# A change to a kernel

A Trainium2 kernel in Tile. Each change is traced through the code before it is run; then its result is given, and at the end why.

## The inputs

From the reference program:

~~~python
D_MODEL = 1024
BATCH = 1
SEQ = 1024
DEPTH = 1
CHUNK = 64
Q_BLOCK = 128
HEAD_DIM = 64
FOX_HEADS = 8
SB_HEADS = 8
FOX_WIDTH = FOX_HEADS * HEAD_DIM
SB_WIDTH = SB_HEADS * HEAD_DIM
MIX_WIDTH = FOX_WIDTH + SB_WIDTH
IN_SPLITS = (FOX_WIDTH, FOX_WIDTH, FOX_WIDTH, FOX_WIDTH, FOX_HEADS,
             SB_WIDTH, SB_WIDTH, SB_WIDTH, SB_WIDTH)
IN_WIDTH = 4 * FOX_WIDTH + FOX_HEADS + 4 * SB_WIDTH
DEEPNORM_ALPHA = (2.0 * DEPTH) ** 0.25
DEEPNORM_BETA = (8.0 * DEPTH) ** -0.25
LN_EPS = 1e-5
kernel_name = "hybrid_fox_stickbreaking_deepnorm_adaln"
_drawn_inputs = setup_inputs
def setup_inputs(seed: int = 0) -> dict:
    key = jax.random.key(seed)
    ks = jax.random.split(key, 16)
    x = jax.random.normal(ks[0], (BATCH, SEQ, D_MODEL), jnp.float32)
    c = jax.random.normal(ks[1], (BATCH, D_MODEL), jnp.float32)
    w_ada = jax.random.normal(ks[2], (DEPTH, D_MODEL, 3 * D_MODEL), jnp.float32) * (0.5 * D_MODEL ** -0.5)
    b_ada = 0.02 * jax.random.normal(ks[3], (DEPTH, 3 * D_MODEL), jnp.float32)
    col_scale = []
    for idx, w in enumerate(IN_SPLITS):
        is_value = idx in (2, 6)
        col_scale.append(jnp.full((w,), DEEPNORM_BETA if is_value else 1.0, jnp.float32))
    col_scale = jnp.concatenate(col_scale)
    w_in = jax.random.normal(ks[4], (DEPTH, D_MODEL, IN_WIDTH), jnp.float32) * (D_MODEL ** -0.5) * col_scale
    b_f = 2.0 + 0.5 * jax.random.normal(ks[5], (DEPTH, FOX_HEADS), jnp.float32)
    w_out = jax.random.normal(ks[6], (DEPTH, MIX_WIDTH, D_MODEL), jnp.float32) * (MIX_WIDTH ** -0.5) * DEEPNORM_BETA
    ln_g = 1.0 + 0.02 * jax.random.normal(ks[7], (DEPTH, D_MODEL), jnp.float32)
    ln_b = 0.02 * jax.random.normal(ks[8], (DEPTH, D_MODEL), jnp.float32)
    return {"x": x, "c": c, "w_ada": w_ada, "b_ada": b_ada, "w_in": w_in, "b_f": b_f,
            "w_out": w_out, "ln_g": ln_g, "ln_b": ln_b}
def setup_inputs(seed=0):
    import zlib
    import numpy as np
    out = dict(_drawn_inputs(seed))
    spreads = {}
    factors = {'b_ada': 8.0, 'b_f': 64.0, 'ln_g': 8.19, 'ln_b': 8.56}
    for name, (base, spread) in spreads.items():
        noise = np.random.default_rng([zlib.crc32(name.encode()), seed]).standard_normal(out[name].shape)
        drawn = base * np.exp(spread * noise) if base else spread * noise
        out[name] = __import__('jax').numpy.asarray(drawn.astype(out[name].dtype))
    for name, factor in factors.items():
        out[name] = (out[name] * factor).astype(out[name].dtype)
    return out
~~~

## The kernel

This version passes the check below.

~~~python
from contextlib import ExitStack
import concourse.bass as bass
import concourse.tile as tile
from concourse import mybir
from concourse.masks import make_identity
from concourse._compat import with_exitstack
F32 = mybir.dt.float32
F32R = mybir.dt.float32r
AF = mybir.ActivationFunctionType
ALU = mybir.AluOpType
P = 128
SEQ = 1024
D = 1024
NB = 8
NPAIR = 8
HD = 64
EPS = 1e-5
ALPHA = 2.0 ** 0.25
SCALE = HD ** -0.5
MASKED = -1.0e30
BIG = 3.0e38
@with_exitstack
def tile_hybrid_layer(
    ctx: ExitStack,
    tc: tile.TileContext,
    x: bass.AP,
    c_t: bass.AP,
    b_ss: bass.AP,
    b_gate: bass.AP,
    w_ss: bass.AP,
    w_gate: bass.AP,
    w_qkg: bass.AP,
    w_v0: bass.AP,
    w_v: bass.AP,
    b_f: bass.AP,
    w_out: bass.AP,
    ln_g: bass.AP,
    ln_b: bass.AP,
    out: bass.AP,
):
    nc = tc.nc
    cp = ctx.enter_context(tc.tile_pool(name="const", bufs=1))
    sb = ctx.enter_context(tc.tile_pool(name="sb", bufs=1))
    ps = ctx.enter_context(tc.tile_pool(name="ps", bufs=1, space=bass.MemoryType.PSUM))
    dr = ctx.enter_context(tc.tile_pool(name="dr", bufs=1, space=bass.MemoryType.DRAM))
    def big(tag, bufs, name, dt=F32, shape=None):
        return sb.tile(shape or [P, 1024], dt, tag=tag, bufs=bufs, name=name)
    def att_tile(name, dt=F32):
        return big("att", 5, name, dt)
    def pt_tile(which, name, dt=F32R, shape=None):
        return big("pth" if which == 0 else "ptl", 3, name, dt, shape)
    def acc_tile(name):
        return ps.tile([P, 512], F32, tag="acc", bufs=2, name=name)
    def t_tile(name):
        return ps.tile([P, 512], F32, tag="T", bufs=2, name=name)
    def s_tile(name):
        return ps.tile([P, 2, 512], F32, tag="S", bufs=2, name=name)
    ident = cp.tile([P, P], F32, tag="ident", name="ident")
    make_identity(nc, ident)
    tri = cp.tile([P, P], F32, tag="tri", name="tri")
    nc.gpsimd.memset(tri, 1.0)
    nc.gpsimd.affine_select(out=tri, in_=tri, pattern=[[1, P]], base=0,
                            channel_multiplier=-1, compare_op=ALU.is_ge, fill=0.0)
    ones = cp.tile([P, P], F32, tag="ones", name="ones")
    nc.gpsimd.memset(ones, 1.0)
    mhalf = cp.tile([P, 1], F32, tag="mhalf", name="mhalf")
    nc.gpsimd.memset(mhalf, -0.5)
    y_dr = dr.tile([NPAIR, P, SEQ], F32, tag="y_dr", name="y_dr")
    f_dr = dr.tile([8, SEQ], F32, tag="f_dr", name="f_dr")
    def load_w(key, src, n):
        r = sb.tile([P, 528], F32, tag="wraw", bufs=2, name=f"wr_{key}")
        nc.sync.dma_start(r[:, :n], src)
        return r
    def split_w(key, r, n):
        hi = sb.tile([P, 528], F32R, tag="whi", bufs=5, name=f"wh_{key}")
        lo = sb.tile([P, 528], F32R, tag="wlo", bufs=5, name=f"wl_{key}")
        nc.gpsimd.tensor_scalar(hi[:, :n], r[:, :n], 1.0, 1.0, op0=ALU.mult, op1=ALU.mult)
        nc.gpsimd.tensor_tensor(lo[:, :n], r[:, :n], hi.bitcast(F32)[:, :n], op=ALU.subtract)
        return hi, lo
    def fetch_half(p, m, h):
        r = load_w(f"{p}_{m}_{h}", w_qkg[p, m, h], 512)
        return split_w(f"{p}_{m}_{h}", r, 512)
    def fetch_m(p, m):
        return [fetch_half(p, m, h) for h in range(2)]
    wss_sb = []
    def load_ss(kb):
        t = sb.tile([P, NB, 256], F32, tag="v", bufs=3, name=f"wss_{kb}")
        nc.sync.dma_start(t, w_ss[kb])
        wss_sb.append(t)
    c_sb = cp.tile([P, NB], F32, tag="c_sb", name="c_sb")
    nc.sync.dma_start(c_sb, c_t)
    load_ss(0)
    xt = []
    def load_x(t):
        xi = att_tile(f"x_{t}") if t < 5 else pt_tile(0, f"x_{t}", F32)
        nc.sync.dma_start(xi, x[t * P:(t + 1) * P, :])
        xt.append(xi)
    for t in range(4):
        load_x(t)
    bss_sb = cp.tile([P, NB, 2], F32, tag="bss", name="bss_sb")
    nc.sync.dma_start(bss_sb, b_ss)
    M0 = (2, 0, 1)
    tiles0 = {m: [fetch_half(0, m, 0)] for m in M0[:2]}
    for t in range(4, NB):
        load_x(t)
    tiles0[1] = [fetch_half(0, 1, 0)]
    load_ss(1)
    load_ss(2)
    bf_sb = cp.tile([P, 8], F32, tag="bf", name="bf_sb")
    nc.sync.dma_start(bf_sb, b_f.to_broadcast([P, 8]))
    cm = cp.tile([P, NB], F32, tag="cm", name="cm")
    sc = cp.tile([P, NB], F32, tag="sc", name="sc")
    nc.scalar.activation(cm, c_sb, AF.Tanh, scale=0.5)
    nc.vector.scalar_tensor_tensor(sc, cm, 1.0, c_sb, op0=ALU.add, op1=ALU.mult)
    nc.vector.tensor_scalar(sc, sc, 0.5, None, op0=ALU.mult)
    def ln_stats(src, name):
        st = sb.tile([P, 2, 6], F32, tag="st", bufs=3, name=f"st_{name}")
        nc.vector.bn_stats(st[:, 0, :], src[:, 0:512])
        nc.vector.bn_stats(st[:, 1, :], src[:, 512:1024])
        mv = sb.tile([P, 2], F32, tag="mv", bufs=3, name=f"mv_{name}")
        nc.vector.bn_aggr(mv, st)
        rs = sb.tile([P, 2], F32, tag="rs", bufs=3, name=f"rs_{name}")
        nc.vector.tensor_scalar_add(rs[:, 0:1], mv[:, 1:2], EPS)
        nc.gpsimd.tensor_tensor(rs[:, 0:1], rs[:, 0:1], mhalf, op=ALU.pow)
        return mv, rs
    u_hi = [big(f"u{kb}", 1, f"uh_{kb}", F32R) for kb in range(NB)]
    u_lo = [big(f"v{kb}", 1, f"ul_{kb}", F32R) for kb in range(NB)]
    modc = cp.tile([P, NB, 2], F32, tag="modc", name="modc")
    def norm_x(t):
        mv, rs = ln_stats(xt[t], f"a{t}")
        nc.gpsimd.tensor_scalar(rs[:, 1:2], mv[:, 0:1], rs[:, 0:1], -1.0, op0=ALU.mult, op1=ALU.mult)
        nc.scalar.activation(xt[t], xt[t], AF.Identity, scale=rs[:, 0:1], bias=rs[:, 1:2])
    def mod_columns(kb):
        w = wss_sb[kb]
        mp = t_tile(f"mp_{kb}")
        if kb == 0:
            for s in range(2):
                for kt in range(NB):
                    nc.tensor.matmul(mp[:, s:s + 1], w[:, kt, s * P:(s + 1) * P], sc[:, kt:kt + 1],
                                     start=(kt == 0), stop=(kt == NB - 1))
        else:
            acc = sb.tile([P, 256], F32, tag="tm", bufs=2, name=f"macc_{kb}")
            nc.vector.tensor_scalar(acc, w[:, 0, :], sc[:, 0:1], None, op0=ALU.mult)
            for kt in range(1, NB):
                nc.vector.scalar_tensor_tensor(acc, w[:, kt, :], sc[:, kt:kt + 1], acc,
                                               op0=ALU.mult, op1=ALU.add)
            for s in range(2):
                nc.tensor.matmul(mp[:, s:s + 1], acc[:, s * P:(s + 1) * P], ones[:, 0:1],
                                 start=True, stop=True)
        nc.vector.tensor_tensor(modc[:, kb, :], mp[:, 0:2], bss_sb[:, kb, :], op=ALU.add)
        nc.vector.tensor_scalar_add(modc[:, kb, 0:1], modc[:, kb, 0:1], 1.0)
    u32 = {}
    def u_half(kb, h):
        if h == 0:
            u32[kb] = big("k", 3, f"u32_{kb}")
        s = slice(h * 512, h * 512 + 512)
        tp = t_tile(f"xT_{kb}_{h}")
        for j in range(4):
            nc.tensor.transpose(tp[:, j * P:(j + 1) * P], xt[4 * h + j][:, kb * P:(kb + 1) * P], ident)
        nc.scalar.activation(u32[kb][:, s], tp, AF.Identity,
                             scale=modc[:, kb, 0:1], bias=modc[:, kb, 1:2])
        nc.scalar.copy(u_hi[kb][:, s], u32[kb][:, s])
        eng = nc.vector if h == 0 or kb < 2 else nc.gpsimd
        eng.tensor_tensor(u_lo[kb][:, s], u32[kb][:, s], u_hi[kb].bitcast(F32)[:, s], op=ALU.subtract)
    def evac_q(p, ch, acc, qst):
        s = slice(ch * 512, ch * 512 + 512)
        for h in range(2):
            r = slice(h * HD, h * HD + HD)
            o = slice((1 - h) * HD, (1 - h) * HD + HD)
            nc.scalar.activation(qst[h][r, s], acc[r, :], AF.Copy, scale=SCALE)
            nc.vector.scalar_tensor_tensor(qst[h][o, s], acc[r, :], SCALE, qst[h].bitcast(F32)[r, s],
                                           op0=ALU.mult, op1=ALU.subtract)
    def evac_k(p, ch, acc, kst, klo):
        s = slice(ch * 512, ch * 512 + 512)
        for h in range(2):
            r = slice(h * HD, h * HD + HD)
            o = slice((1 - h) * HD, (1 - h) * HD + HD)
            nc.scalar.copy(kst[h][r, s], acc[r, :])
            kf = kst[h].bitcast(F32)
            nc.sync.dma_start(kf[o, s], kf[r, s])
            nc.vector.tensor_tensor(klo[r, s], acc[r, :], kf[r, s], op=ALU.subtract)
    def evac_g(p, ch, acc, sg):
        s = slice(ch * 512, ch * 512 + 512)
        e = sb.tile([P, 512], F32, tag="ge", bufs=1, name=f"ge_{p}_{ch}")
        nc.scalar.activation(e, acc, AF.Tanh, scale=0.5)
        nc.vector.scalar_tensor_tensor(sg[:, s], e, 1.0, acc, op0=ALU.add, op1=ALU.mult)
    def m_step(acc, tiles, kt, ch):
        hi, lo = tiles[kt // 4]
        c = slice((kt % 4) * P, (kt % 4) * P + P)
        s = slice(ch * 512, ch * 512 + 512)
        nc.tensor.matmul(acc, hi[:, c], u_hi[kt][:, s], start=(kt == 0), stop=False)
        nc.tensor.matmul(acc, hi[:, c], u_lo[kt][:, s], start=False, stop=False)
        nc.tensor.matmul(acc, lo[:, c], u_hi[kt][:, s], start=False, stop=(kt == NB - 1))
    qst, kst, klo, sgt, vt = {}, {}, {}, {}, {}
    def make_q(p):
        qst[p] = [big("q", 3, f"q_{p}_{h}", F32R) for h in range(2)]
    def make_k(p):
        kst[p] = [big("k", 3, f"k_{p}_{h}", F32R) for h in range(2)]
        klo[p] = big("kl", 2, f"kl_{p}", F32R)
    def make_g(p):
        sgt[p] = big("sg", 2, f"sg_{p}")
    def evac_m(p, m, ch, acc):
        if m == 0:
            evac_q(p, ch, acc, qst[p])
        elif m == 1:
            evac_k(p, ch, acc, kst[p], klo[p])
        else:
            evac_g(p, ch, acc, sgt[p])
    def gen_m(p, m):
        tiles = fetch_m(p, m)
        yield
        (make_q, make_k, make_g)[m](p)
        for ch in range(2):
            acc = acc_tile(f"m_{p}_{m}_{ch}")
            for kt in range(NB):
                m_step(acc, tiles, kt, ch)
                if kt == NB - 1:
                    evac_m(p, m, ch, acc)
                if kt % 2 == 1:
                    yield
    fsb = cp.tile([P, NB, 8], F32, tag="fsb", name="fsb")
    def gen_v(g):
        n = 264 if g == 0 else 256
        quarters = []
        for h in range(4):
            src = w_v0[h] if g == 0 else w_v[g - 1, h]
            quarters.append(split_w(f"v{g}_{h}", load_w(f"v{g}_{h}", src, 2 * n), 2 * n))
        yield
        for p in (2 * g, 2 * g + 1):
            vt[p] = sb.tile([P, NB, 256], F32R, tag="v", bufs=3, name=f"v_{p}")
        for t in range(NB):
            acc = acc_tile(f"v_{g}_{t}")
            ts_ = slice(t * P, (t + 1) * P)
            for kt in range(NB):
                hi, lo = quarters[kt // 2]
                s = slice((kt % 2) * n, (kt % 2) * n + n)
                nc.tensor.matmul(acc[:, :n], u_hi[kt][:, ts_], hi[:, s], start=(kt == 0), stop=False)
                nc.tensor.matmul(acc[:, :n], u_lo[kt][:, ts_], hi[:, s], start=False, stop=False)
                nc.tensor.matmul(acc[:, :n], u_hi[kt][:, ts_], lo[:, s], start=False, stop=(kt == NB - 1))
                if kt == 3:
                    yield
            for i in range(2):
                v4 = vt[2 * g + i].rearrange("p t (x c) -> p t x c", c=HD)
                a4 = acc[:, i * P:(i + 1) * P].rearrange("p (x c) -> p x c", c=HD)
                nc.scalar.copy(v4[:, t, 0::3, :], a4)
                nc.vector.tensor_tensor(v4[:, t, 1:3, :], a4, v4.bitcast(F32)[:, t, 0::3, :],
                                        op=ALU.subtract)
            if g == 0:
                nc.vector.tensor_tensor(fsb[:, t, :], acc[:, 256:264], bf_sb, op=ALU.add)
            yield
    def forget_logs():
        ff = fsb.rearrange("p t h -> p (t h)")
        ab = cp.tile([P, 64], F32, tag="fab", name="fab")
        lf = cp.tile([P, NB, 8], F32, tag="flf", name="flf")
        l2 = lf.rearrange("p t h -> p (t h)")
        pre = cp.tile([P, NB, 8], F32, tag="fpre", name="fpre")
        nc.vector.scalar_tensor_tensor(ab, ff, -1.0, ff, op0=ALU.mult, op1=ALU.max)
        nc.scalar.activation(ab, ab, AF.Exp, scale=-1.0)
        nc.scalar.activation(ab, ab, AF.Ln, bias=1.0)
        nc.vector.scalar_tensor_tensor(l2, ff, 0.0, ab, op0=ALU.min, op1=ALU.subtract)
        nc.vector.memset(pre[:, 0, :], 0.0)
        for t in range(1, NB):
            nc.vector.tensor_tensor(pre[:, t, :], pre[:, t - 1, :], lf[:, t - 1, :], op=ALU.add)
        return lf, pre
    def forget_rows(lf, pre):
        fp = s_tile("fcum")
        for t in range(NB):
            o = fp[:8, t // 4, (t % 4) * P:(t % 4) * P + P]
            nc.tensor.matmul(o, lf[:, t, :], tri, start=True, stop=False)
            nc.tensor.matmul(o, pre[:, t, :], ones, start=False, stop=True)
        fr = att_tile("frow")[:8, :]
        nc.scalar.activation(fr.rearrange("p (a b) -> p a b", a=2), fp[:8], AF.Copy, scale=-1.0)
        nc.sync.dma_start(f_dr, fr)
    fb = {}
    def load_fb(hh):
        fb[hh] = att_tile(f"fb_{hh}")
        nc.sync.dma_start(fb[hh], f_dr[hh:hh + 1, :].to_broadcast([P, SEQ]))
    st_w, st_pt = {}, {}
    def att_scores(u):
        p, h, i = u
        ke = (i + 1) * P
        ns = 1 if ke <= 512 else 2
        w = ke // ns
        r = slice(h * HD, h * HD + HD)
        qs = slice(i * P, i * P + P)
        dg = slice(ke - P, ke)
        if p < 4:
            f = fb[2 * p + h]
            nc.gpsimd.affine_select(out=f[:, dg], in_=f[:, dg], pattern=[[-1, P]], base=0,
                                    channel_multiplier=1, compare_op=ALU.is_ge, fill=MASKED)
        S = s_tile(f"S_{p}_{h}_{i}")
        for s in range(ns):
            ks = slice(s * w, s * w + w)
            nc.tensor.matmul(S[:, s, :w], qst[p][h][:, qs], kst[p][h][:, ks], start=True, stop=False)
            nc.tensor.matmul(S[:, s, :w], qst[p][h][r, qs], klo[p][r, ks], start=False, stop=True)
        v3 = lambda a: a[:, :ke].rearrange("p (a b) -> p a b", a=ns)
        if p < 4:
            a = att_tile(f"a_{p}_{h}_{i}")
            nm = sb.tile([P, 1], F32, tag="nm", bufs=4, name=f"nm_{p}_{h}_{i}")
            l = sb.tile([P, 1], F32, tag="l", bufs=4, name=f"l_{p}_{h}_{i}")
            nc.vector.tensor_tensor_reduce(out=v3(a), in0=S[:, :ns, :w], in1=v3(f),
                                           op0=ALU.add, op1=ALU.min, scale=-1.0, scalar=BIG,
                                           accum_out=nm)
            nc.scalar.activation(a[:, :ke], a[:, :ke], AF.Exp, scale=-1.0, bias=nm, accum_out=l)
            nc.vector.reciprocal(l, l)
            nc.gpsimd.tensor_scalar(a[:, :ke], a[:, :ke], l, 1.0, op0=ALU.mult, op1=ALU.mult)
            st_w[u] = a
        else:
            kp = att_tile(f"kp_{p}_{h}_{i}")
            be = att_tile(f"be_{p}_{h}_{i}")
            nc.scalar.activation(v3(kp), S[:, :ns, :w], AF.Sigmoid, scale=-1.0)
            nc.scalar.activation(v3(be), S[:, :ns, :w], AF.Sigmoid)
            for a, fill in ((kp, 1.0), (be, 0.0)):
                nc.gpsimd.affine_select(out=a[:, dg], in_=a[:, dg], pattern=[[-1, P]], base=-1,
                                        channel_multiplier=1, compare_op=ALU.is_ge, fill=fill)
            rv = kp[:, :ke][:, ::-1]
            nc.vector.tensor_tensor_scan(rv, rv, rv, initial=1.0, op0=ALU.mult, op1=ALU.min)
            nc.gpsimd.tensor_tensor(be[:, :ke - 1], be[:, :ke - 1], kp[:, 1:ke], op=ALU.mult)
            st_w[u] = be
    def att_transpose(u):
        p, h, i = u
        a = st_w.pop(u)
        j, qo = i // 2, (i % 2) * P
        for g in range((i // 4) + 1):
            n = min(4, i + 1 - 4 * g)
            if (p, h, j, g) not in st_pt:
                st_pt[p, h, j, g] = [pt_tile(x, f"pt{x}_{p}_{h}_{j}_{g}", F32R, [P, 4, 256])
                                     for x in range(2)]
            hi, lo = st_pt[p, h, j, g]
            tp = t_tile(f"T_{p}_{h}_{i}_{g}")
            for b in range(n):
                kb = 4 * g + b
                nc.tensor.transpose(tp[:, b * P:(b + 1) * P], a[:, kb * P:(kb + 1) * P], ident)
            t3 = tp[:, :n * P].rearrange("p (a b) -> p a b", a=n)
            nc.scalar.copy(hi[:, :n, qo:qo + P], t3)
            nc.vector.tensor_tensor(lo[:, :n, qo:qo + P], t3, hi.bitcast(F32)[:, :n, qo:qo + P],
                                    op=ALU.subtract)
    y_last = {}
    def att_pv(p, h, j):
        acc = acc_tile(f"pv_{p}_{h}_{j}")
        last = 2 * j + 1
        for kb in range(last + 1):
            hi, lo = st_pt[p, h, j, kb // 4]
            q0 = P if kb == last else 0
            lhs = vt[p][:, kb, h * P:(h + 1) * P]
            nc.tensor.matmul(acc[:, q0:256], lhs, hi[:, kb % 4, q0:], start=(kb == 0), stop=False)
            nc.tensor.matmul(acc[:, q0:256], lhs, lo[:, kb % 4, q0:], start=False, stop=(kb == last))
        r = slice(h * HD, h * HD + HD)
        o = slice((1 - h) * HD, (1 - h) * HD + HD)
        qs = slice(j * 256, j * 256 + 256)
        tm = sb.tile([P, 256], F32, tag="tm", bufs=2, name=f"tm_{p}_{h}_{j}")
        yt = sb.tile([P, 256], F32, tag="yt", bufs=2, name=f"yt_{p}_{h}_{j}")
        nc.scalar.copy(tm[r, :], acc[o, :256])
        nc.vector.tensor_tensor(yt[r, :], acc[r, :256], tm[r, :], op=ALU.add)
        nc.vector.scalar_tensor_tensor(yt[r, :], yt[r, :], 0.5, sgt[p][r, qs], op0=ALU.mult, op1=ALU.mult)
        nc.sync.dma_start(y_dr[p, r, qs], yt[r, :])
    def attention(units, fillers, n_fill, lag=2):
        done = [0]
        total = len(units) * 2
        def fill(step):
            want = n_fill * step // total
            while done[0] < want:
                done[0] += 1
                if next(fillers, "end") == "end":
                    return
        seen = set()
        for k in range(len(units) + lag):
            if k < len(units):
                att_scores(units[k])
            fill(2 * k + 1)
            if k >= lag:
                u = units[k - lag]
                att_transpose(u)
                fill(2 * k + 2)
                seen.add(u)
                if (u[0], u[1], u[2] ^ 1) in seen:
                    att_pv(u[0], u[1], u[2] // 2)
            else:
                fill(2 * k + 2)
        for _ in fillers:
            pass
    def chain(gens):
        for g in gens:
            yield from g
    stile = [s_tile(f"st_{m}") for m in range(2)]
    accs = {m: [stile[m][:, 0, :], stile[m][:, 1, :]] for m in range(2)}
    accs[2] = [acc_tile(f"st_2_{ch}") for ch in range(2)]
    mod_columns(0)
    for t in range(4):
        norm_x(t)
    u_half(0, 0)
    for m in M0:
        m_step(accs[m][0], tiles0[m], 0, 0)
    for t in range(4, NB):
        norm_x(t)
    u_half(0, 1)
    for m in M0:
        m_step(accs[m][1], tiles0[m], 0, 1)
    for m in M0:
        tiles0[m].append(fetch_half(0, m, 1))
    for kb in range(1, NB):
        mod_columns(kb)
        if kb + 2 < NB:
            load_ss(kb + 2)
        for h in range(2):
            u_half(kb, h)
        for m in M0:
            for ch in range(2):
                m_step(accs[m][ch], tiles0[m], kb, ch)
    make_g(0)
    make_q(0)
    make_k(0)
    for m in M0:
        for ch in range(2):
            evac_m(0, m, ch, accs[m][ch])
    for _ in gen_v(0):
        pass
    logs = forget_logs()
    for k, _ in enumerate(gen_m(1, 2)):
        if k == 4:
            forget_rows(*logs)
            load_fb(0)
            load_fb(1)
    gbc = {}
    def gen_gate():
        gbc[0] = att_tile("gate")
        nc.sync.dma_start(gbc[0], b_gate.to_broadcast([P, D]))
        yield
        for h in range(2):
            s = slice(h * 512, h * 512 + 512)
            ga = sb.tile([P, 512], F32, tag="ge", bufs=1, name=f"ga_{h}")
            for kt in range(NB):
                r = load_w(f"g{kt}_{h}", w_gate[kt, :, s], 512)
                if kt == 0:
                    nc.vector.tensor_scalar(ga, r[:, :512], sc[:, 0:1], None, op0=ALU.mult)
                else:
                    nc.vector.scalar_tensor_tensor(ga, r[:, :512], sc[:, kt:kt + 1], ga,
                                                   op0=ALU.mult, op1=ALU.add)
                yield
            gp = t_tile(f"gate_{h}")
            nc.tensor.matmul(gp, ones, ga, start=True, stop=True)
            nc.vector.tensor_tensor(gbc[0][:, s], gp, gbc[0][:, s], op=ALU.add)
            yield
    for p in range(NPAIR - 1):
        gens, n = [], 0
        if p % 2 == 1:
            gens.append(gen_v(p // 2 + 1))
            n += 17
        if 0 < p < NPAIR - 2:
            gens.append(gen_m(p + 1, 2))
            n += 9
        gens.append(gen_m(p + 1, 0))
        gens.append(gen_m(p + 1, 1))
        n += 18
        if p == 4:
            gens.append(gen_gate())
            n += 20
        units = [(p, h, i) for h in range(2) for i in reversed(range(NB))]
        attention(units, chain(gens), n)
        if p + 1 < 4:
            load_fb(2 * p + 2)
            load_fb(2 * p + 3)
    wo = []
    def load_wo():
        for pr in range(NPAIR):
            tag, bufs = (("q", 3), ("k", 3), ("kl", 2), ("v", 3))[pr % 4]
            r = big(tag, bufs, f"wor_{pr}")
            nc.sync.dma_start(r, w_out[pr * P:(pr + 1) * P, :])
            hi = big(f"u{pr}", 1, f"woh_{pr}", F32R)
            lo = big(f"v{pr}", 1, f"wol_{pr}", F32R)
            nc.gpsimd.tensor_scalar(hi, r, 1.0, 1.0, op0=ALU.mult, op1=ALU.mult)
            nc.vector.tensor_tensor(lo, r, hi.bitcast(F32), op=ALU.subtract)
            wo.append((hi, lo))
    p = NPAIR - 1
    units = [(p, h, i + d) for i in range(0, NB, 2) for h in range(2) for d in range(2)]
    attention(units, gen_m(p, 2), 20)
    load_wo()
    lgb = sb.tile([P, 2, 1024], F32, tag="v", bufs=3, name="lngb")
    nc.sync.dma_start(lgb[:, 0, :], ln_g.to_broadcast([P, D]))
    nc.sync.dma_start(lgb[:, 1, :], ln_b.to_broadcast([P, D]))
    gate = gbc[0]
    for t in range(NB):
        ts_ = slice(t * P, (t + 1) * P)
        y32 = sb.tile([P, NPAIR, P], F32, tag="q", bufs=3, name=f"y32_{t}")
        nc.sync.dma_start(y32, y_dr[:, :, ts_].rearrange("a p q -> p a q"))
        yh = pt_tile(0, f"yh_{t}", F32R, [P, NPAIR, P])
        yl = pt_tile(1, f"yl_{t}", F32R, [P, NPAIR, P])
        nc.gpsimd.tensor_scalar(yh, y32, 1.0, 1.0, op0=ALU.mult, op1=ALU.mult)
        nc.vector.tensor_tensor(yl, y32, yh.bitcast(F32), op=ALU.subtract)
        xr = big("k", 3, f"xr_{t}")
        nc.sync.dma_start(xr, x[ts_, :])
        r = att_tile(f"r_{t}")
        for h in range(2):
            s = slice(h * 512, h * 512 + 512)
            acc = acc_tile(f"o_{t}_{h}")
            for pr in range(NPAIR):
                hi, lo = wo[pr]
                nc.tensor.matmul(acc, yh[:, pr, :], hi[:, s], start=(pr == 0), stop=False)
                nc.tensor.matmul(acc, yl[:, pr, :], hi[:, s], start=False, stop=False)
                nc.tensor.matmul(acc, yh[:, pr, :], lo[:, s], start=False, stop=(pr == NPAIR - 1))
            nc.vector.tensor_tensor(r[:, s], acc, gate[:, s], op=ALU.mult)
            nc.vector.scalar_tensor_tensor(r[:, s], xr[:, s], ALPHA, r[:, s], op0=ALU.mult, op1=ALU.add)
        mv, rs = ln_stats(r, f"b{t}")
        for h in range(2):
            s = slice(h * 512, h * 512 + 512)
            nc.vector.scalar_tensor_tensor(r[:, s], r[:, s], mv[:, 0:1], lgb[:, 0, s],
                                           op0=ALU.subtract, op1=ALU.mult)
            nc.vector.scalar_tensor_tensor(r[:, s], r[:, s], rs[:, 0:1], lgb[:, 1, s],
                                           op0=ALU.mult, op1=ALU.add)
            nc.sync.dma_start(out[ts_, s], r[:, s])
_OUTS = [((1024, 1024), 'float32')]
def _layout(i):
    import numpy as np
    w_ada, b_ada, w_in, w_out = (np.asarray(i[k])[0] for k in ('w_ada', 'b_ada', 'w_in', 'w_out'))
    a = {}
    a['x'] = np.asarray(i['x'])[0]
    a['c_t'] = np.asarray(i['c']).reshape(8, 128).T
    a['b_ss'] = np.stack([b_ada[1024:2048].reshape(8, 128), b_ada[:1024].reshape(8, 128)], 2).transpose(1, 0, 2)
    a['b_gate'] = b_ada[None, 2048:]
    ss = np.stack([w_ada[:, 1024:2048], w_ada[:, :1024]], 0).reshape(2, 8, 128, 8, 128)
    a['w_ss'] = ss.transpose(3, 2, 1, 0, 4).reshape(8, 128, 8, 256)
    a['w_gate'] = w_ada[:, 2048:].reshape(8, 128, 1024)
    base = {'q': (0, 2056), 'k': (512, 2568), 'v': (1024, 3080), 'g': (1536, 3592)}
    def cols(n, p):
        o = base[n][p // 4] + (p % 4) * 128
        return w_in[:, o:o + 128]
    m = np.stack([np.stack([cols(n, p) for n in 'qkg'], 0) for p in range(8)], 0)
    a['w_qkg'] = m.reshape(8, 3, 2, 4, 128, 128).transpose(0, 1, 2, 4, 3, 5).reshape(8, 3, 2, 128, 512)
    def quarter(w):
        n = w.shape[1]
        return w.reshape(4, 2, 128, n).transpose(0, 2, 1, 3).reshape(4, 128, 2 * n)
    v = [np.concatenate([cols('v', 2 * g), cols('v', 2 * g + 1)], 1) for g in range(4)]
    a['w_v0'] = quarter(np.concatenate([v[0], w_in[:, 2048:2056]], 1))
    a['w_v'] = np.stack([quarter(w) for w in v[1:]], 0)
    a['b_f'] = np.asarray(i['b_f'])
    a['w_out'] = w_out
    a['ln_g'] = np.asarray(i['ln_g'])
    a['ln_b'] = np.asarray(i['ln_b'])
    return a
def kernel(**inputs):
    import numpy as _np
    import concourse.bacc as _bacc
    import concourse.tile as _tile
    from concourse import mybir as _mybir
    from concourse.bass_utils import run_bass_kernel_spmd as _run
    nc = _bacc.Bacc("TRN2", target_bir_lowering=False, num_devices=1)
    arrays, args = {}, []
    for name, v in _layout(inputs).items():
        a = _np.ascontiguousarray(v)
        arrays[f"in_{name}_dram"] = a
        args.append(nc.dram_tensor(f"in_{name}_dram", a.shape, _mybir.dt.from_np(a.dtype), kind="ExternalInput").ap())
    for i, (shape, dtype) in enumerate(_OUTS):
        dt = _mybir.dt.from_np(_np.dtype(dtype))
        args.append(nc.dram_tensor(f"out_{i}_dram", shape, dt, kind="ExternalOutput").ap())
    with _tile.TileContext(nc) as tc:
        tile_hybrid_layer(tc, *args)
    r = _run(nc, [arrays], core_ids=[0])
    return r.results[0]["out_0_dram"].reshape(1, 1024, 1024)
~~~

## The check

Each version is built for the chip and then run in the instruction-level simulator with its race detector on. The run must end, and the outputs must be finite and agree with the reference within bounds. A version can fail by a data race, a semaphore race, a deadlock, NaN or inf, wrong values, a read of memory that it has not written, or a refusal by the build. The simulator fills memory that was never written with NaN and refuses most reads of bytes that still belong to an earlier tile. Tile gives a tile its slot at its first write; tiles of one tag take their slots in the order in which the code first writes them, while other ready work may be reordered; a deadlock over slots is found when the kernel is built.

## Change 1, to the kernel above

~~~diff
--- before.py
+++ after.py
@@ -30,7 +30,7 @@
     w_ss: bass.AP,
     w_gate: bass.AP,
     w_qkg: bass.AP,
-    w_v0: bass.AP,
+    w_vf: bass.AP,
     w_v: bass.AP,
     b_f: bass.AP,
     w_out: bass.AP,
@@ -99,15 +99,9 @@
         load_x(t)
     bss_sb = cp.tile([P, NB, 2], F32, tag="bss", name="bss_sb")
     nc.sync.dma_start(bss_sb, b_ss)
-    M0 = (2, 0, 1)
-    tiles0 = {m: [fetch_half(0, m, 0)] for m in M0[:2]}
+    load_ss(1)
     for t in range(4, NB):
         load_x(t)
-    tiles0[1] = [fetch_half(0, 1, 0)]
-    load_ss(1)
-    load_ss(2)
-    bf_sb = cp.tile([P, 8], F32, tag="bf", name="bf_sb")
-    nc.sync.dma_start(bf_sb, b_f.to_broadcast([P, 8]))
     cm = cp.tile([P, NB], F32, tag="cm", name="cm")
     sc = cp.tile([P, NB], F32, tag="sc", name="sc")
     nc.scalar.activation(cm, c_sb, AF.Tanh, scale=0.5)
@@ -128,25 +122,29 @@
     modc = cp.tile([P, NB, 2], F32, tag="modc", name="modc")
     def norm_x(t):
         mv, rs = ln_stats(xt[t], f"a{t}")
-        nc.gpsimd.tensor_scalar(rs[:, 1:2], mv[:, 0:1], rs[:, 0:1], -1.0, op0=ALU.mult, op1=ALU.mult)
+        nc.vector.tensor_scalar(rs[:, 1:2], mv[:, 0:1], rs[:, 0:1], -1.0, op0=ALU.mult, op1=ALU.mult)
         nc.scalar.activation(xt[t], xt[t], AF.Identity, scale=rs[:, 0:1], bias=rs[:, 1:2])
     def mod_columns(kb):
         w = wss_sb[kb]
         mp = t_tile(f"mp_{kb}")
-        if kb == 0:
+        if kb < 2:
             for s in range(2):
                 for kt in range(NB):
                     nc.tensor.matmul(mp[:, s:s + 1], w[:, kt, s * P:(s + 1) * P], sc[:, kt:kt + 1],
                                      start=(kt == 0), stop=(kt == NB - 1))
         else:
-            acc = sb.tile([P, 256], F32, tag="tm", bufs=2, name=f"macc_{kb}")
-            nc.vector.tensor_scalar(acc, w[:, 0, :], sc[:, 0:1], None, op0=ALU.mult)
-            for kt in range(1, NB):
-                nc.vector.scalar_tensor_tensor(acc, w[:, kt, :], sc[:, kt:kt + 1], acc,
-                                               op0=ALU.mult, op1=ALU.add)
+            parts = [sb.tile([P, 256], F32, tag=g, bufs=2, name=f"macc_{g}_{kb}") for g in ("tm", "yt")]
+            for kt in range(NB):
+                acc = parts[kt % 2]
+                if kt < 2:
+                    nc.vector.tensor_scalar(acc, w[:, kt, :], sc[:, kt:kt + 1], None, op0=ALU.mult)
+                else:
+                    nc.vector.scalar_tensor_tensor(acc, w[:, kt, :], sc[:, kt:kt + 1], acc,
+                                                   op0=ALU.mult, op1=ALU.add)
             for s in range(2):
-                nc.tensor.matmul(mp[:, s:s + 1], acc[:, s * P:(s + 1) * P], ones[:, 0:1],
-                                 start=True, stop=True)
+                for i, acc in enumerate(parts):
+                    nc.tensor.matmul(mp[:, s:s + 1], acc[:, s * P:(s + 1) * P], ones[:, 0:1],
+                                     start=(i == 0), stop=(i == 1))
         nc.vector.tensor_tensor(modc[:, kb, :], mp[:, 0:2], bss_sb[:, kb, :], op=ALU.add)
         nc.vector.tensor_scalar_add(modc[:, kb, 0:1], modc[:, kb, 0:1], 1.0)
     u32 = {}
@@ -160,7 +158,7 @@
         nc.scalar.activation(u32[kb][:, s], tp, AF.Identity,
                              scale=modc[:, kb, 0:1], bias=modc[:, kb, 1:2])
         nc.scalar.copy(u_hi[kb][:, s], u32[kb][:, s])
-        eng = nc.vector if h == 0 or kb < 2 else nc.gpsimd
+        eng = nc.vector if h == 0 else nc.gpsimd
         eng.tensor_tensor(u_lo[kb][:, s], u32[kb][:, s], u_hi[kb].bitcast(F32)[:, s], op=ALU.subtract)
     def evac_q(p, ch, acc, qst):
         s = slice(ch * 512, ch * 512 + 512)
@@ -220,10 +218,10 @@
                     yield
     fsb = cp.tile([P, NB, 8], F32, tag="fsb", name="fsb")
     def gen_v(g):
-        n = 264 if g == 0 else 256
+        n = 264 if g == 2 else 256
         quarters = []
         for h in range(4):
-            src = w_v0[h] if g == 0 else w_v[g - 1, h]
+            src = w_vf[h] if g == 2 else w_v[g - (g > 2), h]
             quarters.append(split_w(f"v{g}_{h}", load_w(f"v{g}_{h}", src, 2 * n), 2 * n))
         yield
         for p in (2 * g, 2 * g + 1):
@@ -245,7 +243,7 @@
                 nc.scalar.copy(v4[:, t, 0::3, :], a4)
                 nc.vector.tensor_tensor(v4[:, t, 1:3, :], a4, v4.bitcast(F32)[:, t, 0::3, :],
                                         op=ALU.subtract)
-            if g == 0:
+            if g == 2:
                 nc.vector.tensor_tensor(fsb[:, t, :], acc[:, 256:264], bf_sb, op=ALU.add)
             yield
     def forget_logs():
@@ -284,8 +282,8 @@
         r = slice(h * HD, h * HD + HD)
         qs = slice(i * P, i * P + P)
         dg = slice(ke - P, ke)
-        if p < 4:
-            f = fb[2 * p + h]
+        if p >= 4:
+            f = fb[2 * (p - 4) + h]
             nc.gpsimd.affine_select(out=f[:, dg], in_=f[:, dg], pattern=[[-1, P]], base=0,
                                     channel_multiplier=1, compare_op=ALU.is_ge, fill=MASKED)
         S = s_tile(f"S_{p}_{h}_{i}")
@@ -294,7 +292,7 @@
             nc.tensor.matmul(S[:, s, :w], qst[p][h][:, qs], kst[p][h][:, ks], start=True, stop=False)
             nc.tensor.matmul(S[:, s, :w], qst[p][h][r, qs], klo[p][r, ks], start=False, stop=True)
         v3 = lambda a: a[:, :ke].rearrange("p (a b) -> p a b", a=ns)
-        if p < 4:
+        if p >= 4:
             a = att_tile(f"a_{p}_{h}_{i}")
             nm = sb.tile([P, 1], F32, tag="nm", bufs=4, name=f"nm_{p}_{h}_{i}")
             l = sb.tile([P, 1], F32, tag="l", bufs=4, name=f"l_{p}_{h}_{i}")
@@ -354,81 +352,63 @@
         nc.vector.tensor_tensor(yt[r, :], acc[r, :256], tm[r, :], op=ALU.add)
         nc.vector.scalar_tensor_tensor(yt[r, :], yt[r, :], 0.5, sgt[p][r, qs], op0=ALU.mult, op1=ALU.mult)
         nc.sync.dma_start(y_dr[p, r, qs], yt[r, :])
-    def attention(units, fillers, n_fill, lag=2):
-        done = [0]
-        total = len(units) * 2
-        def fill(step):
-            want = n_fill * step // total
-            while done[0] < want:
-                done[0] += 1
-                if next(fillers, "end") == "end":
-                    return
-        seen = set()
-        for k in range(len(units) + lag):
-            if k < len(units):
-                att_scores(units[k])
-            fill(2 * k + 1)
-            if k >= lag:
-                u = units[k - lag]
-                att_transpose(u)
-                fill(2 * k + 2)
-                seen.add(u)
-                if (u[0], u[1], u[2] ^ 1) in seen:
-                    att_pv(u[0], u[1], u[2] // 2)
-            else:
-                fill(2 * k + 2)
-        for _ in fillers:
-            pass
     def chain(gens):
         for g in gens:
             yield from g
+    M0 = (2, 0, 1)
     stile = [s_tile(f"st_{m}") for m in range(2)]
     accs = {m: [stile[m][:, 0, :], stile[m][:, 1, :]] for m in range(2)}
     accs[2] = [acc_tile(f"st_2_{ch}") for ch in range(2)]
-    mod_columns(0)
     for t in range(4):
         norm_x(t)
+    mod_columns(0)
+    tiles0 = {m: [fetch_half(0, m, 0)] for m in M0}
     u_half(0, 0)
+    mod_columns(1)
+    u_half(1, 0)
     for m in M0:
         m_step(accs[m][0], tiles0[m], 0, 0)
     for t in range(4, NB):
         norm_x(t)
     u_half(0, 1)
+    u_half(1, 1)
+    load_ss(2)
     for m in M0:
-        m_step(accs[m][1], tiles0[m], 0, 1)
+        m_step(accs[m][0], tiles0[m], 1, 0)
     for m in M0:
         tiles0[m].append(fetch_half(0, m, 1))
-    for kb in range(1, NB):
-        mod_columns(kb)
-        if kb + 2 < NB:
-            load_ss(kb + 2)
-        for h in range(2):
-            u_half(kb, h)
-        for m in M0:
-            for ch in range(2):
+    for m in M0:
+        for kb in range(2):
+            m_step(accs[m][1], tiles0[m], kb, 1)
+    for kb in range(3, NB):
+        load_ss(kb)
+    mod_columns(2)
+    for h in range(2):
+        u_half(2, h)
+    for kb in range(2, NB):
+        if kb + 1 < NB:
+            mod_columns(kb + 1)
+            for h in range(2):
+                u_half(kb + 1, h)
+        for ch in range(2):
+            for m in M0:
                 m_step(accs[m][ch], tiles0[m], kb, ch)
+    bf_sb = cp.tile([P, 8], F32, tag="bf", name="bf_sb")
+    nc.sync.dma_start(bf_sb, b_f.to_broadcast([P, 8]))
     make_g(0)
     make_q(0)
     make_k(0)
     for m in M0:
         for ch in range(2):
             evac_m(0, m, ch, accs[m][ch])
-    for _ in gen_v(0):
-        pass
-    logs = forget_logs()
-    for k, _ in enumerate(gen_m(1, 2)):
-        if k == 4:
-            forget_rows(*logs)
-            load_fb(0)
-            load_fb(1)
     gbc = {}
     def gen_gate():
-        gbc[0] = att_tile("gate")
+        gt = sb.tile([P, 2, D], F32, tag="v", bufs=3, name="gate")
+        gbc[0] = gt[:, 1, :]
         nc.sync.dma_start(gbc[0], b_gate.to_broadcast([P, D]))
-        yield
         for h in range(2):
             s = slice(h * 512, h * 512 + 512)
-            ga = sb.tile([P, 512], F32, tag="ge", bufs=1, name=f"ga_{h}")
+            ga = gt[:, 0, s]
             for kt in range(NB):
                 r = load_w(f"g{kt}_{h}", w_gate[kt, :, s], 512)
                 if kt == 0:
@@ -436,56 +416,85 @@
                 else:
                     nc.vector.scalar_tensor_tensor(ga, r[:, :512], sc[:, kt:kt + 1], ga,
                                                    op0=ALU.mult, op1=ALU.add)
-                yield
             gp = t_tile(f"gate_{h}")
             nc.tensor.matmul(gp, ones, ga, start=True, stop=True)
             nc.vector.tensor_tensor(gbc[0][:, s], gp, gbc[0][:, s], op=ALU.add)
-            yield
-    for p in range(NPAIR - 1):
-        gens, n = [], 0
-        if p % 2 == 1:
-            gens.append(gen_v(p // 2 + 1))
-            n += 17
-        if 0 < p < NPAIR - 2:
-            gens.append(gen_m(p + 1, 2))
-            n += 9
-        gens.append(gen_m(p + 1, 0))
-        gens.append(gen_m(p + 1, 1))
-        n += 18
-        if p == 4:
-            gens.append(gen_gate())
-            n += 20
-        units = [(p, h, i) for h in range(2) for i in reversed(range(NB))]
-        attention(units, chain(gens), n)
-        if p + 1 < 4:
-            load_fb(2 * p + 2)
-            load_fb(2 * p + 3)
+        yield
+    def gen_forget():
+        forget_rows(*forget_logs())
+        load_fb(0)
+        load_fb(1)
+        yield
     wo = []
     def load_wo():
         for pr in range(NPAIR):
-            tag, bufs = (("q", 3), ("k", 3), ("kl", 2), ("v", 3))[pr % 4]
+            tag, bufs = (("q", 3), ("k", 3), ("kl", 2), ("sg", 2))[pr % 4]
             r = big(tag, bufs, f"wor_{pr}")
             nc.sync.dma_start(r, w_out[pr * P:(pr + 1) * P, :])
             hi = big(f"u{pr}", 1, f"woh_{pr}", F32R)
             lo = big(f"v{pr}", 1, f"wol_{pr}", F32R)
-            nc.gpsimd.tensor_scalar(hi, r, 1.0, 1.0, op0=ALU.mult, op1=ALU.mult)
-            nc.vector.tensor_tensor(lo, r, hi.bitcast(F32), op=ALU.subtract)
+            nc.scalar.copy(hi, r)
+            eng = nc.vector if pr % 2 == 0 else nc.gpsimd
+            eng.tensor_tensor(lo, r, hi.bitcast(F32), op=ALU.subtract)
             wo.append((hi, lo))
-    p = NPAIR - 1
-    units = [(p, h, i + d) for i in range(0, NB, 2) for h in range(2) for d in range(2)]
-    attention(units, gen_m(p, 2), 20)
-    load_wo()
+    slots = [
+        ([gen_v(0), gen_m(1, 2), gen_m(1, 0), gen_m(1, 1)], 44),
+        ([gen_m(2, 2), gen_v(1), gen_m(2, 0), gen_m(2, 1)], 44),
+        ([gen_m(3, 2), gen_m(3, 0), gen_m(3, 1)], 27),
+        ([gen_m(4, 2), gen_v(2), gen_forget(), gen_m(4, 0), gen_m(4, 1)], 45),
+        ([gen_m(5, 2), gen_m(5, 0), gen_m(5, 1)], 27),
+        ([gen_m(6, 2), gen_v(3), gen_m(6, 0), gen_m(6, 1)], 44),
+        ([gen_gate(), gen_m(7, 0), gen_m(7, 1)], 19),
+        ([gen_m(7, 2)], 9),
+    ]
+    LEAD = 4
+    LAG = 2
+    fillers = chain([g for gens, _ in slots for g in gens])
+    done = [0]
+    def fill(step):
+        step += LEAD
+        p = min(step // 32, NPAIR)
+        want = sum(n for _, n in slots[:p])
+        if p < NPAIR:
+            want += slots[p][1] * (step % 32) // 32
+        while done[0] < want:
+            done[0] += 1
+            next(fillers, None)
+    def order(p):
+        if p < 4:
+            return [(p, h, i) for h in range(2) for i in range(NB)]
+        if p < NPAIR - 1:
+            return [(p, h, i) for h in range(2) for i in reversed(range(NB))]
+        return [(p, h, i + d) for i in reversed(range(0, NB, 2)) for h in range(2) for d in (1, 0)]
+    units = [u for p in range(NPAIR) for u in order(p)]
+    seen = set()
+    for k in range(len(units) + LAG):
+        if k < len(units):
+            att_scores(units[k])
+            p, h, i = units[k]
+            if 4 <= p < NPAIR - 1 and i == 0:
+                load_fb(2 * (p - 4) + h + 2)
+        fill(2 * k + 1)
+        if k >= LAG:
+            u = units[k - LAG]
+            att_transpose(u)
+            seen.add(u)
+            fill(2 * k + 2)
+            if (u[0], u[1], u[2] ^ 1) in seen:
+                att_pv(u[0], u[1], u[2] // 2)
+        if k == 16 * (NPAIR - 1) + 4:
+            load_wo()
     lgb = sb.tile([P, 2, 1024], F32, tag="v", bufs=3, name="lngb")
     nc.sync.dma_start(lgb[:, 0, :], ln_g.to_broadcast([P, D]))
     nc.sync.dma_start(lgb[:, 1, :], ln_b.to_broadcast([P, D]))
     gate = gbc[0]
-    for t in range(NB):
+    for t in (6, 7, 4, 5, 2, 3, 0, 1):
         ts_ = slice(t * P, (t + 1) * P)
         y32 = sb.tile([P, NPAIR, P], F32, tag="q", bufs=3, name=f"y32_{t}")
         nc.sync.dma_start(y32, y_dr[:, :, ts_].rearrange("a p q -> p a q"))
         yh = pt_tile(0, f"yh_{t}", F32R, [P, NPAIR, P])
         yl = pt_tile(1, f"yl_{t}", F32R, [P, NPAIR, P])
-        nc.gpsimd.tensor_scalar(yh, y32, 1.0, 1.0, op0=ALU.mult, op1=ALU.mult)
+        nc.scalar.copy(yh, y32)
         nc.vector.tensor_tensor(yl, y32, yh.bitcast(F32), op=ALU.subtract)
         xr = big("k", 3, f"xr_{t}")
         nc.sync.dma_start(xr, x[ts_, :])
@@ -520,7 +529,7 @@
     ss = np.stack([w_ada[:, 1024:2048], w_ada[:, :1024]], 0).reshape(2, 8, 128, 8, 128)
     a['w_ss'] = ss.transpose(3, 2, 1, 0, 4).reshape(8, 128, 8, 256)
     a['w_gate'] = w_ada[:, 2048:].reshape(8, 128, 1024)
-    base = {'q': (0, 2056), 'k': (512, 2568), 'v': (1024, 3080), 'g': (1536, 3592)}
+    base = {'q': (2056, 0), 'k': (2568, 512), 'v': (3080, 1024), 'g': (3592, 1536)}
     def cols(n, p):
         o = base[n][p // 4] + (p % 4) * 128
         return w_in[:, o:o + 128]
@@ -530,10 +539,10 @@
         n = w.shape[1]
         return w.reshape(4, 2, 128, n).transpose(0, 2, 1, 3).reshape(4, 128, 2 * n)
     v = [np.concatenate([cols('v', 2 * g), cols('v', 2 * g + 1)], 1) for g in range(4)]
-    a['w_v0'] = quarter(np.concatenate([v[0], w_in[:, 2048:2056]], 1))
-    a['w_v'] = np.stack([quarter(w) for w in v[1:]], 0)
+    a['w_vf'] = quarter(np.concatenate([v[2], w_in[:, 2048:2056]], 1))
+    a['w_v'] = np.stack([quarter(v[g]) for g in (0, 1, 3)], 0)
     a['b_f'] = np.asarray(i['b_f'])
-    a['w_out'] = w_out
+    a['w_out'] = np.concatenate([w_out[512:], w_out[:512]], 0)
     a['ln_g'] = np.asarray(i['ln_g'])
     a['ln_b'] = np.asarray(i['ln_b'])
     return a
@@ -552,7 +561,7 @@
     for i, (shape, dtype) in enumerate(_OUTS):
         dt = _mybir.dt.from_np(_np.dtype(dtype))
         args.append(nc.dram_tensor(f"out_{i}_dram", shape, dt, kind="ExternalOutput").ap())
-    with _tile.TileContext(nc) as tc:
+    with _tile.TileContext(nc, schedule_with_timeline_sim=True) as tc:
         tile_hybrid_layer(tc, *args)
     r = _run(nc, [arrays], core_ids=[0])
     return r.results[0]["out_0_dram"].reshape(1, 1024, 1024)
~~~

### Trace

**Step 1. The hunks in order.**
- Signature: `w_v0` becomes `w_vf`.
- Load order: `load_ss(1)` moves up. `tiles0`, `load_ss(2)` and `bf_sb` move later.
- `norm_x`: one [P,1] operation moves to VectorE.
- `mod_columns`: kb 1 goes to TensorE. The rest use two partial sums on tags "tm" and "yt", summed in PSUM tag "T".
- `u_half`: the engine for `u_lo[0..1]`, h=1.
- `gen_v`: forget columns move to g == 2.
- `att_scores`: forget pairs are now p >= 4, with `fb[2*(p-4)+h]`.
- `attention` is replaced by one loop over 128 units, with `slots`, `LEAD = 4`, `LAG = 2`.
- Prologue: reordered, with `load_ss(3..7)` ahead of `mod_columns(2)`.
- `gen_gate`: tile on tag "v", inner yields gone.
- `gen_forget`: new, in slot 3.
- `load_wo`: tag "sg" replaces "v", issued inside the loop at k == 116.
- Final loop: order of t, and rounding on ScalarE.
- Layout: pairs and `w_out` halves swapped. `TileContext` gets a keyword.

**Step 2. Layout swap.** Do the columns agree? `base['q'] = (2056, 0)` makes pairs 0..3 stick-breaking and 4..7 forget. `w_v` holds v[0], v[1], v[3], and `w_v[g - (g > 2)]` gives 0, 1, 2 for g = 0, 1, 3. `w_vf` holds v[2] plus the eight forget columns, so n = 264 and 2n = 528 fits `wraw`. `w_out` is rotated by 512 rows to match. The values line up.

**Step 3. `mod_columns`.** For kb = 2, parts[0] sums kt 0,2,4,6 and parts[1] sums kt 1,3,5,7. Each is first written at kt < 2. The two matmuls into `mp[:, s:s+1]` run start then stop, and the group for s=0 closes before s=1 starts. Clearing bits by the second start does not erase the first column's data, as the Trainium skill's PSUM page says that only bits are cleared. This is sound.

**Step 4. `load_ss(3..7)` before `mod_columns(2)`.** Tag "v" has 3 slots. wss_3 follows wss_0, wss_4 follows wss_1, and wss_5 needs wss_2, whose reader is written later. Does that lock? `mod_columns(2)` needs wss_2 (already requested), `sc`, and tags "T", "tm", "yt". None waits on wss_5. That work is ready and may be moved ahead, so the wait resolves. wss_6 and wss_7 follow likewise.

**Step 5. Names moved.** `bf_sb` is made before any call of `gen_v(2)` and is a closure variable. `fb[0]`, `fb[1]` are loaded by `gen_forget` in slot 3, before pair 4. `fb[2]` is loaded after `att_scores((4,0,0))`, the last reader of fb_0. `tiles0` is made before the first `m_step`. These hold.

**Step 6. Yield counts.** `gen_v` yields 1 + 8*2 = 17, `gen_m` yields 1 + 2*4 = 9, `gen_forget` 1, `gen_gate` 1. The slot totals 44, 44, 27, 45, 27, 44, 19, 9 are exact, with running sums 44, 88, 115, 160, 187, 231, 250, 259. So call 45 begins `gen_m(2, 2)`, which fetches. Calls 46..49 run channel 0, and call 49 contains `evac_m(2, 2, 0, acc)`. Calls 50..53 run channel 1.

**Step 7. When pair 2's gate is written.** Tag "sg" has 2 slots, with sg_0 from the prologue and sg_1 from `gen_m(1, 2)` in slot 0. sg_2 needs sg_0 released. The last reader of sg_0 is `sgt[p][r, qs]` in `att_pv(0, 1, 3)`. Pair 0 runs i ascending, so unit 15 is (0,1,7), and its `att_pv` comes at k = 17.
- k = 15, fill(31): step 35, 44 + 44*3//32 = 48.
- k = 15, fill(32): step 36, 44 + 44*4//32 = 49. Call 49 runs `evac_g(2, 0, ...)`, the first write of sg_2. Then `att_pv(0,1,2)`.
- k = 16, fill(33): step 37, want 50. m_2_2_1 is first written.
- k = 16, fill(34): want 52.
- k = 17, fill(35): want 53, evacuation of m_2_2_1.
- k = 17, fill(36): step 40, want 55. `gen_v(1)` starts, and v_1_0 is first written.
- Then `att_pv(0,1,3)`.

So sg_2 is asked for before the last reader of sg_0 is written. Step 4 showed that this alone need not lock. Can that reader run ahead?

**Step 8. The "acc" tag.** It has 2 banks. The order of first writes is m_2_2_0, pv_0_1_2, m_2_2_1, v_1_0, pv_0_1_3. m_2_2_0 is read by `nc.vector.scalar_tensor_tensor(sg[:, s], e, 1.0, acc, ...)`, which writes sg_2. It cannot run without the slot, so m_2_2_0 keeps its bank. pv_0_1_2 finishes and gives its bank to m_2_2_1, whose evacuation also writes sg_2 and keeps that one. v_1_0 finds no bank, and pv_0_1_3 stands behind it in tag order. The reader of sg_0 needs pv_0_1_3. The cycle is: sg_2 waits for sg_0, sg_0 for pv_0_1_3, pv_0_1_3 for a bank of m_2_2_0 or m_2_2_1, and those for sg_2. Reordering cannot break it, because the order inside tag "acc" is fixed.

**Step 9. Tag "v" at pair boundaries.** v_3 is first written in call 56, step 41, k = 18, after `att_pv(0,1,3)` releases v_0. v_4/v_5 are written at call 127, k = 50, past k = 49. v_6/v_7 come at k = 82, past k = 81. These are tight but ordered.

**Step 10. `gen_gate`.** Call 232 needs 19*s//32 = 1, so s = 2, step 194, fill(190), k = 94. The slots hold v_5, v_6, v_7. v_5 is read until `att_pv(5,1,0)` at k = 97. The whole body is emitted at once, including `t_tile("gate_0")`, whose matmul needs `ga` in the unallocated tile. The transposes of units 93..95 are later "T" tiles and stand behind gate_0, yet pair 5's last `att_pv` calls need them. This is a second closed cycle.

**Step 11. Remaining places.** q_1 and k_1 are first written around k = 9 and k = 13, after pair 0's h=0 scores end at k = 7. `load_wo` at k = 116 takes u/v tags, and `gen_m(7, 2)`, the last user of u, reaches call 259 only at step 256, fill(252), k = 125. That needs reordering too, and it is not followed further here. `scalar.copy` into F32R is the form used in `u_half`.

**Step 12. Weighing.** Values and names look consistent. The first fault met is the sg/acc cycle around pair 0's end, made by `LEAD = 4` placing pair 2's gate projection before the last `att_pv` of pair 0. It holds on every schedule that keeps tag order. The gate/T cycle near k = 94 is independent of it. The forecast is a deadlock over slots, found at build.

Verdict before the run: it deadlocks (chance of passing: 5 in 100).

### Result

The version deadlocked.

~~~text
DeadlockException: Deadlock detected!
Tile sg_2_1629 (needed by I-1684, InstTensorScalarPtr from kernel.py::184) is waiting for a slot of tag 'sg' of pool 'sb' (bufs=2); all of that tag's slots are held by sg_0_681, sg_1_1080.
Tile ge_2_1_1772 (needed by I-1773, InstActivation from kernel.py::183) is waiting for a slot of tag 'ge' of pool 'sb' (bufs=1); all of that tag's slots are held by ge_2_0_1682.
Tile v_1_0_1815 (needed by I-1816, InstMatmult from kernel.py::235) is waiting for a slot of tag 'acc' of pool 'ps' (bufs=2); all of that tag's slots are held by m_2_2_0_1630, m_2_2_1_1717.
Tile wh_2_0_1_2243 (needed by I-2245, InstTensorScalarPtr from kernel.py::77) is waiting for a slot of tag 'whi' of pool 'sb' (bufs=5); all of that tag's slots are held by wh_2_0_0_2237, wh_v1_0_1791, wh_v1_1_1797, wh_v1_2_1803, wh_v1_3_1809.
Tile wr_2_1_1_2444 (needed by I-2445, InstDMACopy from kernel.py::72) is waiting for a slot of tag 'wraw' of pool 'sb' (bufs=2); all of that tag's slots are held by wr_2_0_1_2241, wr_2_1_0_2438.
Tile pt0_1_0_1_0_2001 (needed by I-2007, InstTensorCopy from kernel.py::333) is waiting for a slot of tag 'pth' of pool 'sb' (bufs=3); all of that tag's slots are held by pt0_0_1_3_0_1724, pt0_0_1_3_1_1733, pt0_1_0_0_0_1880.
Tile T_1_0_4_0_2150 (needed by I-2151, InstMatmult from kernel.py::331) is waiting for a slot of tag 'T' of pool 'ps' (bufs=2); all of that tag's slots are held by T_1_0_2_0_2003, T_1_0_3_0_2069.
Tile S_1_1_2_2390 (needed by I-2391, InstMatmult from kernel.py::292) is waiting for a slot of tag 'S' of pool 'ps' (bufs=2); all of that tag's slots are held by S_1_1_0_2266, S_1_1_1_2317.
Tile be_1_1_0_2270 (needed by I-2272, InstActivation from kernel.py::310) is waiting for a slot of tag 'att' of pool 'sb' (bufs=5); all of that tag's slots are held by be_1_0_4_1979, be_1_0_5_2044, be_1_0_6_2126, be_1_0_7_2185, kp_1_1_0_2269.
[cut]
~~~

## Trying a fix

Steps 7 and 8 found it: sg_2 waits for sg_0, and v_1_0 finds tag acc held by m_2_2_0 and m_2_2_1. A repair must write pv_0_1_3 before m_2_2_1; LEAD decides that. In this patch step 10's gate is to follow pair 5, and gen_m(7, 2) is to precede pair 7's first att_pv.

~~~diff
--- before.py
+++ after.py
@@ -445,8 +445,8 @@
         ([gen_m(5, 2), gen_m(5, 0), gen_m(5, 1)], 27),
         ([gen_m(6, 2), gen_v(3), gen_m(6, 0), gen_m(6, 1)], 44),
-        ([gen_gate(), gen_m(7, 0), gen_m(7, 1)], 19),
-        ([gen_m(7, 2)], 9),
+        ([gen_m(7, 2), gen_gate(), gen_m(7, 0), gen_m(7, 1)], 28),
+        ([], 0),
     ]
-    LEAD = 4
+    LEAD = 0
     LAG = 2
     fillers = chain([g for gens, _ in slots for g in gens])
~~~

With LEAD = 0, call 49 comes at fill(36), call 50 after att_pv(0,1,3), so one acc bank stays usable. Slot 3 has the same margin. Calls for gen_m(7, 2) finish by k = 101, ahead of the first reader of sg_7 and of load_wo; gen_gate comes at k = 101, after v_5 is released. Each slot still ends before the next pair's scores, with no step to spare. The cut message may hide something else in the tight att tag. Chance of passing: 77 in 100.

The patched version passed the check.

The run confirms that no cycle over slots is left and that the values hold, in the simulator; the patched version was not run on a chip. It cures the fault, and gives up the lead of four steps and all filler work beside pair 7. No run tested either hunk alone. "A repair must write pv_0_1_3 before m_2_2_1" is too strong: a third "sg" slot would also break this cycle, if it fits.

## Why change 1 failed

The deciding rule, stated with the check, is that tiles of one tag are first written in code order. Other ready work may move ahead, but an accumulator cannot pass an earlier one that has no bank.

Before the change, `attention` drained its fillers for each pair, and `gen_m(p + 1, 2)` ran during pair p for p from 1 to 5. So sg_2 was written only after pair 0 had ended, and `bufs=2` was enough.

On a chip. The build stops while the instructions are being ordered, so no program exists and nothing reaches a chip.

The trace in hindsight. Steps 7 and 8 decided it, and their recount gives the same values: 48, 49, 50, 52, 53, 55.

Step 11 is only rough in "q_1 and k_1 are first written around k = 9 and k = 13": k_1 comes with call 40, at step 30, fill(26), k = 12. Its conclusion stands.

Step 11 also leaves out a read before its write. Under `LEAD = 4`, `att_pv(7, 0, 3)` at k = 115 reads columns 768 to 1023 of sg_7, while only call 253 has been reached. Channel 1 of `gen_m(7, 2)` begins with call 256, and reordering cannot supply data that the code writes later.

The second cycle of step 10 follows from the code, but no run showed it alone. In the patched version gate_0 is written at k = 101, after pair 5's last `att_pv` at k = 97, and `gen_m(7, 2)` is fully written at k = 101, before `load_wo` at k = 116.

To carry over. When filler work is spread across pair boundaries by a lead, compute for each tile the step of its first write and the step at which the slot's old holder is last read. If the write comes first, check whether the blocked work holds every slot of another tag that the old reader also needs, or whether a tile that waits for it stands ahead of that reader's tile in the order of such a tag, as gate_0 does in step 10.
